# A change to a kernel

A Trainium2 kernel in raw Bass. Each change is traced through the code before it is run; then its result is given, and at the end why.

## The inputs

From the reference program:

~~~python
D_MODEL = 1024
BATCH = 1
SEQ = 256
DEPTH = 2
GRID_W = 64
CTX_LEN = 256
HEAD_DIM = 64
N_Q_HEADS = 8
N_KV_HEADS = 2
Q_PER_KV = N_Q_HEADS // N_KV_HEADS
ATTN_WIDTH = N_Q_HEADS * HEAD_DIM
KV_WIDTH = N_KV_HEADS * HEAD_DIM
N_FOURIER_GROUPS = 8
FOURIER_GROUP_DIM = 64
FOURIER_WIDTH = N_FOURIER_GROUPS * FOURIER_GROUP_DIM
MIX_WIDTH = ATTN_WIDTH + FOURIER_WIDTH
IN_WIDTH = ATTN_WIDTH + 2 * KV_WIDTH + FOURIER_WIDTH
WINDOW = 128
BLOCK = 128
FFN_HIDDEN = -(-8 * D_MODEL // (3 * 256)) * 256
ROPE_THETA = 10000.0
ROPE_PAIRS_PER_AXIS = HEAD_DIM // 4
RMS_EPS = 1e-6
N_MOD = 6
NEG_INF = -1e30
CHUNK = 64
D_RWKV = D_MODEL // 2
RWKV_HEAD = 64
RWKV_HEADS = D_RWKV // RWKV_HEAD
LORA_W = 64
LORA_A = 64
LORA_V = 32
LORA_G = 160
RWKV_GN_EPS = 64e-5
D_MLSTM = D_MODEL // 2
MLSTM_HEADS = 4
MLSTM_HEAD = D_MLSTM // MLSTM_HEADS
CONV_W = 4
MLSTM_NORM_EPS = 1e-5
D_FF = ((8 * D_MODEL // 3 + 255) // 256) * 256
NORM_EPS = 1e-6
HALF = 0.5
N_GATE = 2 * D_MODEL
def setup_inputs(seed=0):
    out = dict(first_inputs(seed))
    for name, value in second_inputs(seed + 1).items():
        if name != "x":
            out[name + "_2"] = value
    return out
def setup_inputs(seed=0):
    import zlib
    import numpy as np
    out = dict(_drawn_inputs(seed))
    spreads = {}
    factors = {'sink': 8.0,
     'rw_w_up_2': 4.106,
     'rw_a0_2': 3.311,
     'rw_k_k_2': 4.796,
     'rw_k_a_2': 2.863,
     'rw_gn_w_2': 3.502,
     'rw_gn_b_2': 7.171,
     'vres_bias_2': 62.32,
     'ml_conv_b_2': 8.0,
     'ml_i_bias_2': 64.0,
     'ml_norm_w_2': 3.248,
     'vres_down_2': 8.0,
     'vres_up_2': 8.0,
     'ffn2_norm_2': 3.263}
    for name, (base, spread) in spreads.items():
        noise = np.random.default_rng([zlib.crc32(name.encode()), seed]).standard_normal(out[name].shape)
        drawn = base * np.exp(spread * noise) if base else spread * noise
        out[name] = __import__('jax').numpy.asarray(drawn.astype(out[name].dtype))
    for name, factor in factors.items():
        out[name] = (out[name] * factor).astype(out[name].dtype)
    return out
~~~

## The kernel

This version passes the check below. Parts that the changes do not touch are left out, as marked.

~~~python
from contextlib import ExitStack
import numpy as np
import concourse.bass as bass
from concourse import mybir
F32 = mybir.dt.float32
F32R = mybir.dt.float32r
ALU = mybir.AluOpType
ACT = mybir.ActivationFunctionType
AX_X = mybir.AxisListType.X
P = 128
D = 1024
T = 256
KD = D // P
# ... lines 14 to 19 stand in the diff
CHUNK = 64
NC_ = T // CHUNK
UNITS = QT * NC_
RMS_EPS, GN_EPS, ML_EPS = 1e-6, 64e-5, 1e-5
# ... lines 24 to 42 left out
PIECES = 4
# ... lines 44 to 51 left out
LEVELS = [2, 4, 8, 16, 32]
# ... lines 53 to 67 left out
def constants():
# ... lines 69 to 82 left out
    norm = 1.0 / np.sqrt(T * HD)
# ... lines 84 to 109 left out
    c2 = dict(ident=np.eye(P), ones=np.ones((P, P)), headones=two, headsum=headsum.reshape(P, -1),
# ... lines 111 to 114 left out
              eps_rms=np.full((P, 1), RMS_EPS), eps_gn=np.full((P, 1), GN_EPS), eps_ml=np.full((P, 1), ML_EPS),
              one=np.ones((P, 1)), **{f"lev{m}": block(m) for m in LEVELS}, **{"self": self_})
# ... lines 117 to 124 left out
def program(nc, wa, wd, c1_in, c2_in, vec_in, small_in, four_in, x_in, ctx_in, out):
    with ExitStack() as ctx:
        def sb(name, *shape, dtype=F32):
            return ctx.enter_context(nc.sbuf_tensor(name, [P, *shape], dtype))
        def sem(name):
            return ctx.enter_context(nc.semaphore(name))
        ring_a = sb("ring_a", 2, 2, KD, P)
        ring_d = sb("ring_d", 2, KD, P)
        x = sb("x", KD, T)
# ... lines 134 to 139 stand in the diff
        c2 = sb("c2", C2_N)
        vec = sb("vec", V_N)
        mod = sb("mod", LAYERS * NMOD, 2)
        gain = sb("gain", LAYERS, 4, KD, 2)
        cs = sb("cs", KD, 2)
        omka = sb("omka", LAYERS * QT)
        ada_rows = sb("ada_rows", 2, 2 * P)
        vfirst = sb("vfirst", QT, T)
        h_hi, h_lo = (sb(n, KD, T, dtype=F32R) for n in ("h_hi", "h_lo"))
        t_hi, t_lo = (sb(n, 2, KD, P, dtype=F32R) for n in ("t_hi", "t_lo"))
        with nc.sbuf_tensor("work", [P, WORK], F32) as work:
# ... lines 151 to 155 left out
        ps = ctx.enter_context(nc.psum_tensor("ps", [P, 8, 512], F32))
        def const(name):
            return c2[:, C2[name][0]:C2[name][1]]
        def vcol(name, k):
            return vec[:, V[name][0] + k:V[name][0] + k + 1]
# ... lines 161 to 194 left out
        mix = work[:, shared:shared + KD * 2 * T].rearrange("p (a b) -> p a b", b=2 * T)
# ... lines 196 to 229 left out
        a_loaded = [sem("a_loaded0"), sem("a_loaded1")]
        d_loaded = [sem("d_loaded0"), sem("d_loaded1")]
        a_used, d_used = sem("a_used"), sem("d_used")
        early_loaded = [sem(f"early_loaded{i}") for i in range(ADA_EARLY)]
        in_loaded, vec_loaded, c2_loaded, const_loaded, small_loaded, out_stored = (
            sem(n) for n in ("in_loaded", "vec_loaded", "c2_loaded", "const_loaded", "small_loaded", "out_stored"))
        cs_ready, ada_early, ada_row, ada_turned, ada_free, gain_ready = (
            sem(n) for n in ("cs_ready", "ada_early", "ada_row", "ada_turned", "ada_free", "gain_ready"))
        onto_scaled, onto_part = sem("onto_scaled"), sem("onto_part")
        norm_sq, norm_sum, norm_rt, norm_rstd, norm_scaled, norm_out = (
            sem(n) for n in ("norm_sq", "norm_sum", "norm_rt", "norm_rstd", "norm_scaled", "norm_out"))
# ... lines 241 to 246 stand in the diff
        rope_rot, rope_sin, rope_cos, rope_out = (sem(n) for n in ("rope_rot", "rope_sin", "rope_cos", "rope_out"))
        fo_dft, fo_fu, fo_ch, fo_fm, fo_w, fo_out = (
            sem(n) for n in ("fo_dft", "fo_fu", "fo_ch", "fo_fm", "fo_w", "fo_out"))
        at_sc, at_s, at_mx, at_nm, at_exp, at_den, at_rd, at_pn, at_tr, at_pt, at_pv, at_o = (
            sem(f"at_{n}") for n in ("sc", "s", "mx", "nm", "exp", "den", "rd", "pn", "tr", "pt", "pv", "o"))
        z_zero, kab = sem("z_zero"), sem("kab")
        rw_v, rw_a, rw_p, vres_v, vres_a, vres_p, lev_v, lev_a, lev_p, lev_g, ch_v, ch_a, ch_p = (
            sem(n) for n in ("rw_v", "rw_a", "rw_p", "vres_v", "vres_a", "vres_p", "lev_v", "lev_a", "lev_p", "lev_g",
                             "ch_v", "ch_a", "ch_p"))
        ml_v, ml_a, ml_p = (sem(n) for n in ("ml_v", "ml_a", "ml_p"))
        mh_arg, mh_s, mh_em, mh_nd, mh_am, mh_pm, mh_ee, mh_ems, mh_dn, mh_abs, mh_rc, mh_h = (
            sem(f"mh_{n}") for n in ("arg", "s", "em", "nd", "am", "pm", "ee", "ems", "dn", "abs", "rc", "h"))
        t_hi_ready, t_half, t_even, t_done, t_free = (
            sem(n) for n in ("t_hi_ready", "t_half", "t_even", "t_done", "t_free"))
        br_ready, br_part, br_free = (sem(n) for n in ("br_ready", "br_part", "br_free"))
# ... lines 262 to 276 left out
        n_id = {}
        order = []
        for l in range(LAYERS):
            order += [("pre_mix", l, 0), ("pre_mix", l, 1)]
            order += [("post_mix", l, 0), ("pre_ffn", l, 0), ("post_ffn", l, 0)]
            if l == 0:
                order += [("post_mix", l, 1), ("pre_ffn", l, 1), ("post_ffn", l, 1)]
# ... lines 284 to 289 stand in the diff
            n_id[key] = i
            if key[0] == "pre_mix":
                n_two[key] = len(n_two)
            if key[0] in ("post_mix", "post_ffn"):
                onto_id[key] = len(onto_id)
        ffns = [(0, 0), (0, 1), (1, 0)] + [(2, 0), (3, 0), (4, 0), (5, 0)]
        a_dram_ffn = [A_B1[0] + PROJ1 + OUT1, A_B1[1] + PROJ1 + OUT1,
                      A_B2[0], A_B2[0] + FT + PROJ2 + BR2 + OUT2, A_B2[1], A_B2[1] + FT + PROJ2 + BR2 + OUT2]
# ... lines 298 to 338 left out
        def wait(eng, semaphore, value, i=None, step=2):
            if i is not None:
                eng.wait_ge(semaphore, i * step + value)
            elif value > 0:
                eng.wait_ge(semaphore, value)
# ... lines 344 to 353 left out
        def shift_of(l, part, which):
            return lambda k: mod[:, l * NMOD + part * KD + k, which:which + 1]
        def gain_of(l, i, which):
            return lambda k: gain[:, l, i, k, which:which + 1]
# ... lines 358 to 361 left out
        def _(sp):
# ... lines 363 to 370 left out
            for name, first, count, call in stages:
# ... lines 372 to 393 left out
                load_d(d0, d0 % 2, wd[dd], wait=call > 0)
                load_a(c0 + 2, c0 % 2, wa[first + 2])
                load_d(d0 + 1, (d0 + 1) % 2, wd[dd + 1], wait=call > 0)
# ... lines 397 to 405 left out
            sp.wait_ge(norm_out, n_id[("final", 0, 0)] + 1)
            sp.dma_start(out, nsq[:, :, :]).then_inc(out_stored, 16)
            sp.wait_ge(out_stored, 16)
        @block.gpsimd
        def _(pool):
            def rest_h(key):
                sid = split_id[key]
                for k in range(KD):
                    pool.wait_ge(hh_ready, sid * KD + k + 1)
                    nc.gpsimd.tensor_tensor(h_lo[:, k, :], nsq[:, k, :], h_hi[:, k, :].bitcast(F32), ALU.subtract)\
                        .then_inc(hl_ready if k < KD - 1 else norm_out, 1)
            for l, which in ((0, 0), (0, 1), (1, 0)):
                rest_h(("pre_ffn", l, which))
            pool.wait_ge(norm_out, n_id[("post_ffn", 1, 0)] + 1)
            pool.wait_ge(fo_out, 3 * QT)
            nc.gpsimd.memset(z[:, :, 0:1], 0.0).then_inc(z_zero, 1)
            for l in range(LAYERS):
# ... lines 423 to 425 left out
                def rest_t(t, i=None):
                    n, c = l * NT2 + t, chunk0[f"proj2{l}"] + t // 2
                    wait(pool, t_hi_ready, n + 1, i, 4)
                    for part in range(2):
                        k = slice(part * KD // 2, (part + 1) * KD // 2)
# ... lines 431 to 437 stand in the diff
                rest_t(2)
                with pool.Fori(0, NT2 // 4 - 1) as i:
                    for u in range(4):
# ... lines 441 to 447 stand in the diff
            act.dma_start(c2[:, :], c2_in).then_inc(c2_loaded, 16)
            act.dma_start(x[:, :, :], x_in).then_inc(in_loaded, 16)
            act.dma_start(xc, ctx_in).then_inc(in_loaded, 16)
            act.wait_ge(vec_loaded, 16)
            nc.scalar.activation(cs[:, :, :].rearrange("p k w -> p (k w)"),
                                 vec[:, V["c"][0]:V["c"][1]], ACT.Silu).then_inc(cs_ready, 1)
            def norm(key, src, call=None, ready=None, onto=None, first=None, also=None):
                n = n_id[key]
                if call is not None:
                    round_a(call, 0)
                if first is not None:
                    first()
                for i in range(PIECES):
                    k = slice(i * KD // PIECES, (i + 1) * KD // PIECES)
                    if ready is not None:
                        act.wait_ge(resid, PIECES * ready + i + 1)
                    if onto is not None and i < PIECES - 1:
                        act.wait_ge(onto_part, (PIECES - 1) * onto_id[onto] + i + 1)
                    elif onto is not None:
                        act.wait_ge(norm_out, n_id[onto] + 1)
                    nc.scalar.activation(nsq[:, k, :], src[:, k, :], ACT.Square).then_inc(norm_sq, 1)
                nc.scalar.activation(warm[:, n:n + 1], const("one"), ACT.Sqrt)
                if also is not None:
                    also()
                act.wait_ge(norm_sum, n + 1)
                if n:
                    act.wait_ge(norm_rstd, n)
                nc.scalar.activation(nrt[:, :], ps[:, 6, 0:T], ACT.Sqrt, bias=const("eps_rms"),
                                     scale=1.0 / D).then_inc(norm_rt, 1)
            def round_a(call, f, i=None):
                c, t = chunk0[f"ffn{call}"] + f, call * FT + f
                n = 16 * (c // 2 + 1)
                act.wait_ge(a_loaded[c % 2], n if i is None else i * 16 + n)
                wait(act, gu_done, t - 1, i)
                for part in range(2):
                    nc.scalar.copy(w_hi[:, f % 2, part], ring_a[:, c % 2, part]).then_inc(hi_a, 1)
            def round_d(call, f, i=None):
                d = call * FT + f
                n = 16 * (d // 2 + 1)
# ... lines 487 to 495 stand in the diff
                        gains, shift = modulated
# ... lines 497 to 510 stand in the diff
                        round_d(call, f + 1, i)
                tile(0)
                tile(1)
                with act.Fori(0, FT // 2 - 2) as i:
                    tile(2, i)
                    tile(3, i)
                tile(FT - 2)
                tile(FT - 1)
            def tile_ready(stage, i):
                if i % 2:
                    act.wait_ge(a_used, chunk0[stage] + i // 2 + 1)
# ... lines 522 to 539 left out
            def attention(call, l, which):
                n_keys = 2 * T if which == 0 else T
                def exps(u):
# ... lines 543 to 546 left out
                    nc.scalar.activation(probs[:, u % 2, 0:n_keys], s_sb[:, u % 2, 0:n_keys], ACT.Exp,
                                         bias=tiny[:, u % 2, 1:2], accum_out=tiny[:, u % 2, 2:3])
                    nc.scalar.activation(tiny[:, u % 2, 3:4], vcol("sink", l * 8 + h), ACT.Exp,
                                         bias=tiny[:, u % 2, 1:2]).then_inc(at_exp, 1)
# ... lines 551 to 589 left out
            for l in range(LAYERS):
# ... lines 591 to 593 left out
                for which in range(2):
# ... lines 595 to 598 left out
                    ins.then_inc(norm_out, 1)
# ... lines 600 to 616 left out
                for j in range(KD):
                    empty(f"out1{l}", j, mix[:, j, 0:n_q], slice(0, n_q))
                for which in ([0, 1] if l == 0 else [0]):
                    act.wait_ge(proj_free, tile0[f"out1{l}"] + KD)
                    norm(("post_mix", l, which), mix[:, :, token_cols(l, which)])
                    call = 2 * l + which
                    g0, g1 = fill(f"M{l}{which}")
# ... lines 624 to 640 stand in the diff
                    if t % 2 == 0:
                        wait(act, a_loaded[c % 2], 16 * (c // 2 + 1), i, 16)
# ... lines 643 to 649 stand in the diff
                else:
                    act.wait_ge(br_free, KD * l)
                def empty_t(t, i=None):
                    wait(act, t_done, l * NT2 + t + 1, i, 4)
                    to = z[:, t, 1:T + 1] if i is None else z[:, bass.ds(i * 4 + t, 1), 1:T + 1]
                    src = ps[:, 4 + t % 2, 0:T]
                    nc.scalar.activation(to, src if i is None else src.rearrange("p (a b) -> p a b", a=1), ACT.Copy)\
# ... lines 657 to 678 left out
                act.wait_ge(rw_v, RV.at("mix", l))
# ... lines 680 to 684 left out
                for j in range(QT):
                    ins = nc.scalar.activation(lw[:, j, :], ps[:, j // 2, j % 2 * T:j % 2 * T + T], ACT.Sigmoid,
                                               bias=vcol(f"w0{l}", j))
                ins.then_inc(rw_a, 1)
                act.wait_ge(rw_p, RP.at("la", l))
                for j in range(QT):
                    ins = nc.scalar.activation(aa[:, j, :], ps[:, 2 + j // 2, j % 2 * T:j % 2 * T + T], ACT.Sigmoid,
                                               bias=vcol(f"a0{l}", j))
# ... lines 693 to 698 left out
                if l:
                    act.wait_ge(vres_p, 1)
                    for j in range(QT):
                        ins = nc.scalar.activation(vg[:, j, :], ps[:, j // 2, j % 2 * T:j % 2 * T + T], ACT.Sigmoid,
                                                   bias=vcol("vbias1", j))
# ... lines 704 to 736 left out
                nc.scalar.activation(nsq[:, :, :], nsq[:, :, :], ACT.Silu).then_inc(ml_a, 1)
# ... lines 738 to 750 left out
                nc.scalar.activation(hN, hc, ACT.Square).then_inc(ml_a, 1)
                empty_gate(gates_at("mean", 1)[0])
                act.wait_ge(ml_p, MP.at("var", l))
                nc.scalar.activation(yb, ps[:, 2:4, :].rearrange("p a (b t) -> p (a b) t", t=T), ACT.Sqrt,
                                     bias=const("eps_ml"), scale=1.0 / P).then_inc(ml_a, 1)
# ... lines 756 to 774 left out
                nc.scalar.activation(small_y[:, 4, :], small_y[:, 3, :], ACT.Sqrt, bias=const("eps_gn"),
                                     scale=1.0 / HD).then_inc(rw_a, 1)
                act.wait_ge(rw_p, RP.at("yT", l))
                src = ps[0:64, 0:4, :].rearrange("p b (u c) -> p (b u) c", c=P)
                for h in range(2):
                    ins = nc.scalar.copy(units(tmp)[h * 64:h * 64 + 64, :, :], src[:, :, h * 64:h * 64 + 64])
# ... lines 781 to 789 stand in the diff
            dve.wait_ge(vec_loaded, 16)
            for l in range(LAYERS):
                ka0, ka1 = V[f"k_a{l}"]
                ins = nc.vector.tensor_scalar(omka[:, l * QT:(l + 1) * QT], vec[:, ka0:ka1], -1.0, 1.0,
                                              ALU.mult, ALU.add)
            ins.then_inc(kab, 1)
            b0 = V["b_ada"][0]
            def ada(g, i=None):
                u, at = g % 2, g * 2
                dve.wait_ge(ada_turned, g + 1 if i is None else i * 2 + (g + 1))
                to = slice(at, at + 2) if i is None else bass.ds(i * 4 + at, 2)
                bias = slice(b0 + at, b0 + at + 2) if i is None else bass.ds(i * 4 + (b0 + at), 2)
                nc.vector.tensor_tensor(
                    mod[:, to, :], ps[:, 4 + u, T:T + 4].rearrange("p (a b) -> p a b", b=2),
                    vec[:, bias][:, :, None].to_broadcast([P, 2, 2]), ALU.add).then_inc(ada_free, 1)
            def gains(done, chunks, which):
                dve.wait_ge(ada_free, chunks)
                parts = [(1, "pre_mix", 1.0), (2, "post_mix", 0.0), (4, "pre_ffn", 1.0), (5, "post_ffn", 0.0)]
                for l, i in which:
                    part, name, plus = parts[i]
# ... lines 810 to 815 left out
            def norm(key, src, gains, dst, shifted=False, onto=None, also=None):
                n = n_id[key]
                if n_two.get(key):
                    dve.wait_ge(norm_scaled, n_two[key] * KD)
                dve.wait_ge(norm_rt, n + 1)
                nc.vector.reciprocal(rstd[:, :], nrt[:, :]).then_inc(norm_rstd, 1)
                if also is not None:
                    also()
                dve.wait_ge(norm_rstd, n + 1)
                def scale(k):
                    return nc.vector.scalar_tensor_tensor(dst[:, k, :], src[:, k, :], gains(k), rstd[:, :],
                                                          ALU.mult, ALU.mult)
                if onto is not None:
                    m, step = onto_id[key], KD // PIECES
                    for i in range(PIECES + 1):
                        if i < PIECES:
                            for k in range(i * step, (i + 1) * step):
                                ins = scale(k)
                            ins.then_inc(onto_scaled, 1)
                        if i:
                            ks = slice((i - 1) * step, i * step)
                            dve.wait_ge(onto_scaled, PIECES * m + i)
                            nc.vector.tensor_tensor(onto[:, ks, :], onto[:, ks, :], dst[:, ks, :], ALU.add)\
                                .then_inc(onto_part if i < PIECES else norm_out, 1)
                    return
                for k in range(KD):
                    ins = scale(k)
                    if shifted:
# ... lines 844 to 862 stand in the diff
                    rest_a(call, 0)
                dve.wait_ge(norm_rt, n + 1)
                nc.vector.reciprocal(rstd[:, :], nrt[:, :]).then_inc(norm_rstd, 1)
                dve.wait_ge(norm_rstd, n + 1)
                for k in range(KD):
                    if gains is None:
                        ins = nc.vector.tensor_tensor(hn[:, k, :], src[:, k, :], rstd[:, :], ALU.mult)
                    else:
# ... lines 871 to 884 stand in the diff
                    wait(dve, hid_rounded, t + 1, i)
                    nc.vector.tensor_tensor(hid_lo[:, f % 2, :], hid[:, f % 2, :], hid_hi[:, f % 2, :].bitcast(F32),
                                            ALU.subtract).then_inc(hid_ready, 1)
                    if f + 2 < FT:
                        rest_a(call, f + 2, i)
                    if f + 1 < FT:
                        rest_d(call, f + 1, i)
                tile(0)
                tile(1)
                with dve.Fori(0, FT // 2 - 2) as i:
                    tile(2, i)
                    tile(3, i)
                tile(FT - 2)
                tile(FT - 1)
            def attention(call, l, which):
# ... lines 900 to 917 left out
                def normalise(u):
# ... lines 919 to 923 left out
                    nc.vector.reciprocal(tiny[:, r, 5:6], tiny[:, r, 4:5]).then_inc(at_rd, 1)
# ... lines 925 to 938 left out
            for l in range(LAYERS):
# ... lines 940 to 963 left out
                nc.vector.tensor_tensor(qr, raw[:, 1:5, 0:T], rtmp[:, 1:5, :], ALU.add).then_inc(rope_out, 1)
# ... lines 965 to 969 left out
                for which in ([0, 1] if l == 0 else [0]):
# ... lines 971 to 973 left out
                    dve.wait_ge(norm_out, n_id[("post_mix", l, which)] + 1)
                    g0, g1 = fill(f"M{l}{which}")
                    ada(g0)
                    dve.wait_ge(a_used, chunk0[f"ffn{2 * l + which}"])
# ... lines 978 to 981 left out
                    if l == 1:
                        gains(5, LAYERS * NMOD // 2, [(1, 3)])
                    ffn(2 * l + which)
                    dve.wait_ge(ffn_out, 2 * l + which + 1)
                    norm(("post_ffn", l, which), mixed, gain_of(l, 3, which), hn, onto=res)
            def per_channel(name, l):
# ... lines 988 to 1004 stand in the diff
                norm_split(("mix", l, 0), x, None, per_channel("mix", l))
                zr, zk, zv = (z[:, a:a + QT, 1:T + 1] for a in (R0, K0, V0))
                p0 = l * NT2
                dve.wait_ge(t_free, p0 + MIXED)
                nc.vector.tensor_tensor(diff, z[:, 0:MIXED, 0:T], z[:, 0:MIXED, 1:T + 1], ALU.subtract)\
# ... lines 1010 to 1032 left out
                else:
                    dve.wait_ge(vres_a, 1)
                    nc.vector.tensor_tensor(e1, vfirst[:, :, :], zv, ALU.subtract).then_inc(vres_v, 1)
# ... lines 1036 to 1038 left out
                    nc.vector.tensor_tensor(zv, zv, e1, ALU.add).then_inc(vres_v, 1)
# ... lines 1040 to 1193 left out
                for c in range(NC_):
# ... lines 1195 to 1211 left out
                    if c:
                        dve.wait_ge(ch_v, CV.at("nu", step))
                        nc.vector.tensor_tensor(state[:, (c + 1) % 2], sp_, sdec, ALU.add).then_inc(ch_v, 1)
# ... lines 1215 to 1224 left out
                nc.vector.tensor_tensor(units(yy), yps, wide_stat(1), ALU.add).then_inc(rw_v, 1)
# ... lines 1226 to 1230 left out
                nc.vector.reciprocal(stat(5), stat(4)).then_inc(rw_v, 1)
# ... lines 1232 to 1239 left out
                nc.vector.tensor_tensor(tmp, tmp, bon, ALU.add).then_inc(rw_v, 1)
# ... lines 1241 to 1243 left out
                for n in range(KD):
                    r = l * KD + n
                    if n % 2:
                        dve.wait_ge(a_used, chunk0[f"br{l}"] + n // 2 + 1)
                    else:
                        dve.wait_ge(br_ready, r // 2 + 1)
                    nc.vector.tensor_tensor(umix[:, n, :], ps[:, 4 + n % 2, 0:T], gate_a[:, n, :], ALU.mult)\
                        .then_inc(br_part, 1)
                    nc.vector.tensor_tensor(xs[:, n % 2, :], ps[:, 4 + n % 2, T:2 * T], gate_b[:, n, :], ALU.mult)\
# ... lines 1253 to 1269 stand in the diff
            ones, ident = const("ones"), const("ident")
            def chunk_here(c, slot, i=None):
                n = 16 * (c // 2 + 1)
                pe.wait_ge(a_loaded[slot], n if i is None else i * 16 + n)
# ... lines 1274 to 1298 left out
            def norm(key):
                n = n_id[key]
                if n:
                    pe.wait_ge(norm_rt, n)
                for k in range(KD):
                    pe.wait_ge(norm_sq, PIECES * n + k * PIECES // KD + 1)
                    mm = nc.tensor.matmul(ps[:, 6, 0:T], ones, nsq[:, k, :], start=(k == 0), stop=(k == KD - 1))
                mm.then_inc(norm_sum, 1)
            def split_product(out, parts, start, stop):
                hi, lo, to_hi, to_lo = parts
                nc.tensor.matmul(out, hi, to_hi, start=start, stop=False, skip_group_check=True)
                nc.tensor.matmul(out, hi, to_lo, start=False, stop=False, skip_group_check=True)
                return nc.tensor.matmul(out, lo, to_hi, start=False, stop=stop, skip_group_check=True)
            def split_here(key, k):
                if k < KD - 1:
# ... lines 1314 to 1325 stand in the diff
                            split_here(key, k)
                        for part in range(2):
                            mm = split_product(ps[:, 4 + f % 2, part * T:part * T + T],
                                               (w_hi[:, f % 2, part, k, :], w_lo[:, f % 2, part, k, :],
                                                h_hi[:, k, :], h_lo[:, k, :]),
                                               start=(k == 0 and part == 0), stop=(k == KD - 1))
                    mm.then_inc(gu_done, 1)
                def down(f, i=None):
                    d = d0 + f
                    wait(pe, d_used, d + 1, i)
                    wait(pe, hid_ready, d + 1, i)
                    for n in range(KD):
                        mm = split_product(ps[:, n // 2, n % 2 * T:n % 2 * T + T],
                                           (d_hi[:, f % 2, n, :], d_lo[:, f % 2, n, :],
                                            hid_hi[:, f % 2, :], hid_lo[:, f % 2, :]),
# ... lines 1341 to 1346 stand in the diff
                    for u in range(2):
                        gate_up(2 + u, i)
                        down(1 + u, i)
                down(FT - 1)
            def tile_done(mm, stage, i):
                mm.then_inc(a_used if i % 2 else proj_ready, 1)
# ... lines 1353 to 1450 left out
            for l in range(LAYERS):
# ... lines 1452 to 1459 left out
                pe.wait_ge(norm_out, n_id[("pre_mix", l, 1)] + 1)
# ... lines 1461 to 1485 left out
                for which in ([0, 1] if l == 0 else [0]):
# ... lines 1487 to 1490 left out
                    else:
                        pe.wait_ge(hid_mul, FT)
# ... lines 1493 to 1495 left out
                    norm(("pre_ffn", l, which))
                    ada_turn(g1)
                    pe.wait_ge(ada_free, g1 + 1)
                    ffn(2 * l + which, ("pre_ffn", l, which))
# ... lines 1500 to 1507 stand in the diff
                    if part == 0:
                        wait(pe, t_half, p0 + t + 1, i, 4)
                    elif last_of_chunk(t):
                        wait(pe, a_used, c0 + t // 2 + 1, i, 2)
                    else:
                        wait(pe, t_even, l * ((NT2 - 1) // 2) + t // 2 + 1, i, 2)
                def tile(t, i=None, bank=4):
                    wait(pe, t_free, p0 + t - 1, i, 4)
# ... lines 1516 to 1751 left out
                for n in range(KD):
# ... lines 1753 to 1758 left out
                    branch(n, 0).then_inc(a_used if n % 2 else br_ready, 1)
                for n in range(KD // 2):
                    c = chunk0[f"out2{l}"] + n
                    chunk_here(c, c % 2)
                    for i in range(2):
                        for k in range(KD):
                            if n == 0 and i == 0:
                                pe.wait_ge(br_free, l * KD + k + 1)
# ... lines 1767 to 1774 stand in the diff
    return w.reshape(k // P, P, n // P, P).transpose(2, 1, 0, 3)
def chunks_of(tiles):
    if len(tiles) % 2:
        tiles = np.concatenate([tiles, np.zeros_like(tiles[:1])])
# ... lines 1779 to 1782 left out
def lay_out(a):
# ... lines 1784 to 1795 left out
    for l in range(LAYERS):
        w = a["w_in_2"][l]
        at = 0
        part = {}
# ... lines 1800 to 1811 left out
        up = a["vres_up_2"][l - 1] if l else zeros(32, 512)
# ... lines 1813 to 1856 left out
~~~

## The check

Each version is built for the chip and then run in the instruction-level simulator with its race detector on. The run must end, and the outputs must be finite and agree with the reference within bounds. A version can fail by a data race, a semaphore race, a deadlock, NaN or inf, wrong values, a read of memory that it has not written, or a refusal by the build. The simulator fills memory that was never written with NaN and refuses most reads of bytes that still belong to an earlier tile.

## Change 1, to the kernel above

~~~diff
--- before.py
+++ after.py
@@ -14,6 +14,7 @@
 LAYERS = 2
 FFN = 2816
 FT = FFN // P
+LATE_FROM = 3
 NMOD = 6 * KD
 HD = 64
 QT = 4
@@ -134,6 +135,7 @@
         nsq = sb("nsq", KD, T)
         nrt = sb("nrt", T)
         rstd = sb("rstd", T)
+        gu = sb("gu", 2, 2 * T)
         warm = sb("warm", 32)
         sg = sb("sg", 2, T)
         hid = sb("hid", 2, T)
@@ -241,6 +243,7 @@
         proj_ready, proj_free = sem("proj_ready"), sem("proj_free")
         hi_a, hi_d, v_ready, hh_ready, hl_ready = (
             sem(n) for n in ("hi_a", "hi_d", "v_ready", "hh_ready", "hl_ready"))
+        gu_scaled = sem("gu_scaled")
         gu_done, dn_done, sg_ready, hid_mul, hid_rounded, hid_ready, ffn_out = (
             sem(n) for n in ("gu_done", "dn_done", "sg_ready", "hid_mul", "hid_rounded", "hid_ready", "ffn_out"))
         resid = sem("resid")
@@ -284,6 +287,7 @@
         for l in range(LAYERS):
             order += [("ffn1", l, 0), ("mix", l, 0), ("ffn2", l, 0)]
         order.append(("final", 0, 0))
+        v_id = {key: i for i, key in enumerate(k for k in order if k[0] in ("pre_ffn", "mix"))}
         split_id = {key: i for i, key in enumerate(k for k in order if k[0] in ("pre_ffn", "ffn1", "mix", "ffn2"))}
         n_two, onto_id = {}, {}
         for i, key in enumerate(order):
@@ -431,7 +435,6 @@
                         done = t_half if part == 0 else a_used if last_of_chunk(t) else t_even
                         nc.gpsimd.tensor_tensor(t_lo[:, t % 2, k], ring_a[:, c % 2, t % 2, k],
                                                 t_hi[:, t % 2, k].bitcast(F32), ALU.subtract).then_inc(done, 1)
-                rest_h(("ffn1", l, 0))
                 rest_t(0)
                 rest_h(("mix", l, 0))
                 rest_t(1)
@@ -441,7 +444,6 @@
                         rest_t(3 + u, i)
                 for t in range(NT2 - 4, NT2):
                     rest_t(t)
-                rest_h(("ffn2", l, 0))
         @block.scalar
         def _(act):
             act.dma_start(vec[:, :], vec_in).then_inc(vec_loaded, 16)
@@ -487,9 +489,32 @@
                 act.wait_ge(d_loaded[d % 2], n if i is None else i * 16 + n)
                 wait(act, dn_done, d - 1, i)
                 nc.scalar.copy(d_hi[:, f % 2], ring_d[:, d % 2]).then_inc(hi_d, 1)
-            def round_h(sid, modulated=None):
+            def late_norm(key, call, ready=None, onto=None, ring_waits=False):
+                n = n_id[key]
+                for i in range(PIECES):
+                    if i == (PIECES - 1 if ring_waits else 0):
+                        round_a(call, 0)
+                    if ready is not None:
+                        act.wait_ge(resid, PIECES * ready + i + 1)
+                    elif i < PIECES - 1:
+                        act.wait_ge(onto_part, (PIECES - 1) * onto_id[onto] + i + 1)
+                    else:
+                        act.wait_ge(norm_out, n_id[onto] + 1)
+                    for k in range(i * KD // PIECES, (i + 1) * KD // PIECES):
+                        nc.scalar.activation(h_hi[:, k, :], x[:, k, :], ACT.Identity, scale=vcol(f"{key[0]}{key[1]}", k))\
+                            .then_inc(hh_ready, 1)
+                for i in range(PIECES):
+                    k = slice(i * KD // PIECES, (i + 1) * KD // PIECES)
+                    nc.scalar.activation(nsq[:, k, :], x[:, k, :], ACT.Square).then_inc(norm_sq, 1)
+                nc.scalar.activation(warm[:, n:n + 1], const("one"), ACT.Sqrt)
+                round_a(call, 1)
+                act.wait_ge(norm_sum, n + 1)
+                act.wait_ge(norm_rstd, n)
+                nc.scalar.activation(nrt[:, :], ps[:, 6, 0:T], ACT.Sqrt, bias=const("eps_rms"),
+                                     scale=1.0 / D).then_inc(norm_rt, 1)
+            def round_h(key, modulated=None):
                 for k in range(KD):
-                    act.wait_ge(v_ready, sid * KD + k + 1)
+                    act.wait_ge(v_ready, v_id[key] * KD + k + 1)
                     if modulated is None:
                         nc.scalar.copy(h_hi[:, k, :], nsq[:, k, :]).then_inc(hh_ready, 1)
                     else:
@@ -497,14 +522,19 @@
                         nc.scalar.activation(nsq[:, k, :], hn[:, k, :], ACT.Identity, scale=gains(k), bias=shift(k))
                         nc.scalar.activation(h_hi[:, k, :], hn[:, k, :], ACT.Identity, scale=gains(k), bias=shift(k))\
                             .then_inc(hh_ready, 1)
-            def ffn(call):
-                round_a(call, 1)
+            def ffn(call, late=False):
+                if not late:
+                    round_a(call, 1)
                 round_d(call, 0)
                 def tile(f, i=None):
                     t = call * FT + f
-                    wait(act, gu_done, t + 1, i)
+                    if late:
+                        wait(act, gu_scaled, t + 1 - LATE_FROM * FT, i)
+                    else:
+                        wait(act, gu_done, t + 1, i)
                     wait(act, hid_mul, t - 1, i)
-                    nc.scalar.activation(sg[:, f % 2, :], ps[:, 4 + f % 2, 0:T], ACT.Silu).then_inc(sg_ready, 1)
+                    gate = gu[:, f % 2, 0:T] if late else ps[:, 4 + f % 2, 0:T]
+                    nc.scalar.activation(sg[:, f % 2, :], gate, ACT.Silu).then_inc(sg_ready, 1)
                     if f + 2 < FT:
                         round_a(call, f + 2, i)
                     if f + 1 < FT:
@@ -624,17 +654,15 @@
                     ada(g0)
                     norm(("pre_ffn", l, which), x[:, :, :] if which == 0 else xc, call, onto=("post_mix", l, which),
                          also=lambda: ada(g1))
-                    round_h(split_id[("pre_ffn", l, which)], (gain_of(l, 2, which), shift_of(l, 3, which)))
+                    round_h(("pre_ffn", l, which), (gain_of(l, 2, which), shift_of(l, 3, which)))
                     ffn(call)
                     act.wait_ge(dn_done, (call + 1) * FT)
                     acc = ps[:, 0:4, :].rearrange("p a (b t) -> p (a b) t", t=T)
                     norm(("post_ffn", l, which), acc, also=lambda: nc.scalar.copy(
                         mix[:, :, token_cols(l, which)], acc).then_inc(ffn_out, 1))
             for l in range(LAYERS):
-                norm(("ffn1", l, 0), x[:, :, :], 3 + 2 * l, ready=3 * l - 1 if l else None,
-                     onto=None if l else ("post_ffn", 1, 0))
-                round_h(split_id[("ffn1", l, 0)])
-                ffn(3 + 2 * l)
+                late_norm(("ffn1", l, 0), 3 + 2 * l, ready=3 * l - 1 if l else None, onto=None if l else ("post_ffn", 1, 0))
+                ffn(3 + 2 * l, late=True)
                 c0 = chunk0[f"proj2{l}"]
                 def round_t(t, i=None):
                     n, c = l * NT2 + t, c0 + t // 2
@@ -643,7 +671,7 @@
                     wait(act, t_done, n - 1, i, 4)
                     nc.scalar.copy(t_hi[:, t % 2], ring_a[:, c % 2, t % 2]).then_inc(t_hi_ready, 1)
                 norm(("mix", l, 0), x[:, :, :], ready=3 * l, first=lambda: round_t(0))
-                round_h(split_id[("mix", l, 0)])
+                round_h(("mix", l, 0))
                 round_t(1)
                 if l == 0:
                     act.wait_ge(z_zero, 1)
@@ -781,9 +809,8 @@
                 ins.then_inc(rw_a, 1)
                 empty_gate(gates_at("y", 1)[0])
                 act.wait_ge(br_free, (l + 1) * KD)
-                norm(("ffn2", l, 0), x[:, :, :], 4 + 2 * l, ready=3 * l + 1)
-                round_h(split_id[("ffn2", l, 0)])
-                ffn(4 + 2 * l)
+                late_norm(("ffn2", l, 0), 4 + 2 * l, ready=3 * l + 1, ring_waits=True)
+                ffn(4 + 2 * l, late=True)
             norm(("final", 0, 0), x[:, :, :], ready=3 * LAYERS - 1)
         @block.vector
         def _(dve):
@@ -844,19 +871,37 @@
                         ins.then_inc(norm_scaled, 1)
                 if not shifted:
                     ins.then_inc(norm_out, 1)
-            def rest_a(call, f, i=None):
+            def rest_a(call, f, i=None, parts=(0, 1)):
                 c, t = chunk0[f"ffn{call}"] + f, call * FT + f
-                for part in range(2):
+                for part in parts:
                     n = 2 * t + part + 1
                     dve.wait_ge(hi_a, n if i is None else i * 4 + n)
                     ins = nc.vector.tensor_tensor(w_lo[:, f % 2, part], ring_a[:, c % 2, part],
                                                   w_hi[:, f % 2, part].bitcast(F32), ALU.subtract)
-                ins.then_inc(a_used, 1)
+                if 1 in parts:
+                    ins.then_inc(a_used, 1)
             def rest_d(call, f, i=None):
                 d = call * FT + f
                 wait(dve, hi_d, d + 1, i)
                 nc.vector.tensor_tensor(d_lo[:, f % 2], ring_d[:, d % 2], d_hi[:, f % 2].bitcast(F32), ALU.subtract)\
                     .then_inc(d_used, 1)
+            def late_split(key, call, before=None, ring_waits=False):
+                if not ring_waits:
+                    rest_a(call, 0)
+                for k in range(KD):
+                    if ring_waits and k % 2 == 0:
+                        if k == KD - 2:
+                            rest_a(call, 0, parts=(0,))
+                        before(k // 2)
+                        if k == KD - 2:
+                            rest_a(call, 0, parts=(1,))
+                    elif before is not None and k % 2 == 0:
+                        for i in ([0, 1] if k == 0 else [k // 2 + 1] if k // 2 + 1 < PIECES else []):
+                            before(i)
+                    dve.wait_ge(hh_ready, split_id[key] * KD + k + 1)
+                    nc.vector.scalar_tensor_tensor(h_lo[:, k, :], x[:, k, :], vcol(f"{key[0]}{key[1]}", k),
+                                                   h_hi[:, k, :].bitcast(F32), ALU.mult, ALU.subtract)\
+                        .then_inc(hl_ready if k < KD - 1 else norm_out, 1)
             def norm_split(key, src, call=None, gains=None):
                 n, sid = n_id[key], split_id[key]
                 if call is not None:
@@ -871,14 +916,25 @@
                         ins = nc.vector.scalar_tensor_tensor(nsq[:, k, :], src[:, k, :], gains(k), rstd[:, :],
                                                              ALU.mult, ALU.mult)
                     ins.then_inc(v_ready, 1)
-            def ffn(call):
+            def ffn(call, late=None):
                 rest_a(call, 1)
                 rest_d(call, 0)
+                if late is not None:
+                    dve.wait_ge(norm_rt, n_id[late] + 1)
+                    nc.vector.reciprocal(rstd[:, :], nrt[:, :]).then_inc(norm_rstd, 1)
+                    dve.wait_ge(norm_rstd, n_id[late] + 1)
                 def tile(f, i=None):
                     t = call * FT + f
+                    up = ps[:, 4 + f % 2, T:2 * T]
+                    if late is not None:
+                        up = gu[:, f % 2, T:2 * T]
+                        wait(dve, gu_done, t + 1, i)
+                        nc.vector.tensor_tensor(gu[:, f % 2, :].rearrange("p (a t) -> p a t", t=T),
+                                                ps[:, 4 + f % 2, :].rearrange("p (a t) -> p a t", t=T),
+                                                rstd[:, :][:, None, :].to_broadcast([P, 2, T]), ALU.mult)\
+                            .then_inc(gu_scaled, 1)
                     wait(dve, sg_ready, t + 1, i)
-                    nc.vector.tensor_tensor(hid[:, f % 2, :], sg[:, f % 2, :], ps[:, 4 + f % 2, T:2 * T], ALU.mult)\
-                        .then_inc(hid_mul, 1)
+                    nc.vector.tensor_tensor(hid[:, f % 2, :], sg[:, f % 2, :], up, ALU.mult).then_inc(hid_mul, 1)
                     wait(dve, hid_mul, t + 1, i)
                     wait(dve, dn_done, t - 1, i)
                     nc.vector.tensor_copy(hid_hi[:, f % 2, :], hid[:, f % 2, :]).then_inc(hid_rounded, 1)
@@ -988,17 +1044,21 @@
                 return lambda k: vcol(f"{name}{l}", k)
             def v(name, l):
                 dve.wait_ge(rw_v, RV.at(name, l))
+            def half_onto(b):
+                xx = x[:, 2 * b:2 * b + 2, :]
+                nc.vector.scalar_tensor_tensor(xx, ps[:, b, :].rearrange("p (a t) -> p a t", t=T), 0.5, xx,
+                                               ALU.mult, ALU.add).then_inc(resid, 1)
             def half_onto_x():
                 for b in range(PIECES):
-                    xx = x[:, 2 * b:2 * b + 2, :]
-                    nc.vector.scalar_tensor_tensor(xx, ps[:, b, :].rearrange("p (a t) -> p a t", t=T), 0.5, xx,
-                                                   ALU.mult, ALU.add).then_inc(resid, 1)
+                    half_onto(b)
             def wide(bank):
                 return ps[:, bank:bank + 2, :].rearrange("p a (b t) -> p (a b) t", t=T)
             dve.wait_ge(norm_out, n_id[("post_ffn", 1, 0)] + 1)
             for l in range(LAYERS):
-                norm_split(("ffn1", l, 0), x, 3 + 2 * l, per_channel("ffn1", l))
-                ffn(3 + 2 * l)
+                if l:
+                    dve.wait_ge(dn_done, (3 + 2 * l) * FT)
+                late_split(("ffn1", l, 0), 3 + 2 * l, half_onto if l else None)
+                ffn(3 + 2 * l, late=("ffn1", l, 0))
                 dve.wait_ge(dn_done, (4 + 2 * l) * FT)
                 half_onto_x()
                 dve.wait_ge(resid, PIECES * (3 * l + 1))
@@ -1253,17 +1313,16 @@
                         .then_inc(br_part, 1)
                     dve.wait_ge(br_part, 2 * r + 2)
                     nc.vector.tensor_tensor(umix[:, n, :], umix[:, n, :], xs[:, n % 2, :], ALU.add).then_inc(br_free, 1)
-                for n in range(KD // 2):
+                def mixed_onto(n):
                     dve.wait_ge(a_used, chunk0[f"out2{l}"] + n + 1)
                     xx = x[:, 2 * n:2 * n + 2, :]
                     nc.vector.tensor_tensor(xx, xx, ps[:, n, :].rearrange("p (a b) -> p a b", b=T), ALU.add)\
                         .then_inc(resid, 1)
-                dve.wait_ge(resid, PIECES * (3 * l + 2))
-                norm_split(("ffn2", l, 0), x, 4 + 2 * l, per_channel("ffn2", l))
-                ffn(4 + 2 * l)
-                dve.wait_ge(dn_done, (5 + 2 * l) * FT)
-                half_onto_x()
-                dve.wait_ge(resid, PIECES * (3 * l + 3))
+                late_split(("ffn2", l, 0), 4 + 2 * l, mixed_onto, ring_waits=True)
+                ffn(4 + 2 * l, late=("ffn2", l, 0))
+            dve.wait_ge(dn_done, (3 + 2 * LAYERS) * FT)
+            half_onto_x()
+            dve.wait_ge(resid, PIECES * 3 * LAYERS)
             norm(("final", 0, 0), x, lambda k: vcol("final", k), nsq)
         @block.tensor
         def _(pe):
@@ -1314,12 +1373,14 @@
                     pe.wait_ge(hl_ready, split_id[key] * (KD - 1) + k + 1)
                 else:
                     pe.wait_ge(norm_out, n_id[key] + 1)
-            def ffn(call, key):
+            def ffn(call, key, late=False):
                 c0, d0 = chunk0[f"ffn{call}"], call * FT
                 def gate_up(f, i=None):
                     c, t = c0 + f, d0 + f
                     wait(pe, a_used, c + 1, i)
-                    if f >= 2 or call:
+                    if f >= 2 and late:
+                        wait(pe, gu_scaled, t - 1 - LATE_FROM * FT, i)
+                    elif f >= 2 or call:
                         wait(pe, hid_mul, t - 1, i)
                     for k in range(KD):
                         if f == 0:
@@ -1341,6 +1402,8 @@
                                            start=(f == 0 and n % 2 == 0), stop=(f == FT - 1))
                     mm.then_inc(dn_done, 1)
                 gate_up(0)
+                if late:
+                    norm(key)
                 gate_up(1)
                 down(0)
                 with pe.Fori(0, (FT - 2) // 2) as i:
@@ -1500,8 +1563,7 @@
                     norm(("post_ffn", l, which))
             heads = [(slice(0, 64), 0), (slice(64, 128), 1)]
             for l in range(LAYERS):
-                norm(("ffn1", l, 0))
-                ffn(3 + 2 * l, ("ffn1", l, 0))
+                ffn(3 + 2 * l, ("ffn1", l, 0), late=True)
                 norm(("mix", l, 0))
                 p0, c0 = l * NT2, chunk0[f"proj2{l}"]
                 def tile_here(t, part, i=None):
@@ -1767,8 +1829,7 @@
                             mm = nc.tensor.matmul(ps[:, n, i * T:(i + 1) * T], ring_a[:, c % 2, i, k, :], umix[:, k, :],
                                                   start=(k == 0), stop=(k == KD - 1))
                     mm.then_inc(a_used, 1)
-                norm(("ffn2", l, 0))
-                ffn(4 + 2 * l, ("ffn2", l, 0))
+                ffn(4 + 2 * l, ("ffn2", l, 0), late=True)
             norm(("final", 0, 0))
 def tiles_of(w):
     k, n = w.shape
~~~

### Trace

1. The diff, in order.
- `LATE_FROM = 3`; SBUF `gu` [P, 2, 2T] fp32, 4096 bytes per partition; semaphore `gu_scaled`; `v_id` numbers only `pre_ffn` and `mix`.
- Pool loses `rest_h` for `ffn1` and `ffn2`.
- ACT gains `late_norm` (h_hi from x, then squares into nsq, then sqrt); `round_h` takes a key; the late `tile` reads gu.
- DVE: `rest_a` gets `parts`; `late_split` writes h_lo; the late `ffn` forms rstd and scales banks 4/5 into gu; `half_onto` and `mixed_onto` are interleaved by piece; the closing residual moves after the loop.
- PE: `norm(key)` moves behind `gate_up(0)`; `gate_up` waits on `gu_scaled`.

2. Algebra. `late_norm` writes `x * vcol` to h_hi, and DVE writes `x * vcol - h_hi` to h_lo. The product is linear and rstd depends only on the token column, held alike on all partitions because bank 6 is a product with `ones`. Scaling both 256-column halves by `rstd[:, None, :]` before Silu gives the normalised result. The column `f"{key[0]}{key[1]}"` is the one `per_channel("ffn1", l)` names.

3. Operands. The gu write has output [P,2,T] in SBUF, one PSUM input and one SBUF input; the Trainium skill on PSUM allows one tensor input from PSUM on VectorE. The new h_hi and h_lo instructions use SBUF fp32 or f32r views of full partition height. The space total cannot be formed, since `WORK` and others are left out.

4. Can the late start deadlock? ACT runs `round_a(call,0)`, eight h_hi, four squares, `round_a(call,1)`, `norm_sum`, sqrt, then `round_d(call,0)`. DVE runs `rest_a(call,0)`, eight h_lo, `rest_a(call,1)`, `rest_d(call,0)`, then `norm_rt`. PE runs `gate_up(0)`, norm, `gate_up(1)`. `rest_d` needs `round_d`, which follows the sqrt; the sqrt needs PE's norm, which needs `gate_up(0)`; that needs `a_used` c+1 and the eighth `norm_out`, both made by DVE before `rest_d`. `round_a(call,1)` waits gu_done ≥ call*FT, all earlier tiles. The previous reciprocal gives norm_rstd ≥ n. The graph has no cycle.

5. The `ring_waits` path in ffn2. ACT: resid 4(3l+1)+1 to +3 with k=0..5, then `round_a`, then +4 with k=6,7. DVE: k=0 `before(0)`, k=2 `before(1)`, k=4 `before(2)`, k=6 `rest_a` part 0, `before(3)`, part 1. At k=6 part 0 needs one `hi_a`, issued by ACT after k=5 with no further DVE help; its ring slot is freed once out2 chunk 2 is used. Could the DVE increment of `a_used` satisfy `mixed_onto(3)`, which waits chunk0+4? Only part 1 increments, and it follows that wait, so PE's four come first.

6. `half_onto` at l=1. DVE waits dn_done ≥ 5*FT, calls 0 to 4. k=0 runs pieces 0 and 1, k=2 piece 2, k=4 piece 3, k=6 none. ACT waits 8+i+1, and resid stands at 8 beforehand (4 from ffn1, 4 from out2). `rest_a(5,0)` comes before these, but ACT's matching `round_a` is at i=0 before its resid wait. The final value is 4*6=24, and dn_done waits 7*FT for seven calls. Counts agree.

7. Is x read stale by DVE, given that the Trainium skill on VectorE says consecutive ops do not make a read-after-write safe? `late_split` waits `hh_ready` for k, which ACT raises after the resid of that piece, raised by the write. The removed resid wait in ffn2 is therefore replaced piece by piece.

8. gu life. Tile f writes gu[f%2] after gu_done t+1. Tile f-2's Silu read finished before sg_ready t-1, and tile f-1 on DVE waited for sg_ready t. The up half was read by the product that DVE waited for with hid_mul t-1. The read of `up` in this tile follows sg_ready t+1, which ACT raises after gu_scaled, so the write has landed.

9. Banks 4/5. Call 3, f=2: gu_scaled ≥ 66+2-1-66 = 1, tile 0 scaled. In the loop, f=2 with i=5 waits 11, tile 10 of that call scaled. Call 4, f=2: 88+2-1-66 = 23. f=0 and f=1 use hid_mul ≥ t-1: for f=0 tile FT-2 of the previous call, bank 4; for f=1 tile FT-1, bank 5. In ffn2 the branch reads of 4/5 also matter: PE's out2 waits br_free for each k first, and PE runs in program order. Calls 3 to 6 are all late, so `gu_scaled` counts without a gap.

10. Banks 0 to 3. `gate_up(0)` starts while DVE reads them, but touches only bank 4, and the norm only 6. `down(0)` waits hid_ready, which DVE raises after all its residual pieces. No bank meets two engines.

11. h_hi, h_lo and nsq reuse. `round_a(call,0)` alone covers gu_done only to call*FT-1, leaving the last tile open. ACT's first h_hi write also waits resid (after dn_done of the whole call) or, for call 3, onto_part, which follows the post_ffn norm and ACT's own dn_done wait. DVE's h_lo follows hh_ready. nsq squares come after all resid waits, and ACT had waited for the earlier norm_sum; in ffn2, br_free too.

12. rstd. The reciprocal follows norm_rt n+1 and precedes the first scaling through norm_rstd n+1. Earlier readers are on DVE and have chained waits between. nrt is overwritten only after norm_rstd n.

13. Mixed incrementers. `hl_ready` gets 7 per split, and `norm_out` one, now from DVE for ffn1 and ffn2 and from Pool for mix. Pool's mix begins on `hh_ready` of mix, which follows ffn1's completion; DVE's ffn2 follows PE's use of mix. `v_ready` is raised only by `norm_split`, now for `pre_ffn` and `mix`: v_id 0 to 4 matches.

14. Removed Pool blocks. `rest_t(0)` of l=1 can be reached earlier, but waits t_hi_ready NT2+1, and ACT raises it after its last `empty_gate` of l=0, which waits t_done for the earlier user of the slot. The z memset keeps its waits.

15. Weighing. The riskiest new access is DVE reading x right after its own residual write, closed by `dve.wait_ge(hh_ready, ...)`; next is the refill of banks 4/5, closed by `wait(pe, gu_scaled, t - 1 - LATE_FROM * FT, i)`. What remains is the unseen space total and the left-out SP loads. The forecast is a pass.

Verdict before the run: it passes the check (chance of passing: 85 in 100).

### Result

The version passed the check. It also gave the right result on a Trainium2 chip.

## Why change 1 passed

A near version failed with a semaphore race:

~~~text
SemaphoreRace: DVE (I-5276) increments semaphore 104:a_used from 180 to 181 and is not ordered after SP (I-635)'s wait for it >= 180, which can be met by PE (I-11698) (incremented it to 180) and also by this update: on hardware the wait may pass after either.
~~~

From that version to this one:

~~~diff
--- before.py
+++ after.py
@@ -490,8 +490,9 @@
                 wait(act, dn_done, d - 1, i)
                 nc.scalar.copy(d_hi[:, f % 2], ring_d[:, d % 2]).then_inc(hi_d, 1)
-            def late_norm(key, call, ready=None, onto=None):
-                round_a(call, 0)
+            def late_norm(key, call, ready=None, onto=None, ring_waits=False):
                 n = n_id[key]
                 for i in range(PIECES):
+                    if i == (PIECES - 1 if ring_waits else 0):
+                        round_a(call, 0)
                     if ready is not None:
                         act.wait_ge(resid, PIECES * ready + i + 1)
@@ -809,5 +810,5 @@
                 empty_gate(gates_at("y", 1)[0])
                 act.wait_ge(br_free, (l + 1) * KD)
-                late_norm(("ffn2", l, 0), 4 + 2 * l, ready=3 * l + 1)
+                late_norm(("ffn2", l, 0), 4 + 2 * l, ready=3 * l + 1, ring_waits=True)
                 ffn(4 + 2 * l, late=True)
             norm(("final", 0, 0), x[:, :, :], ready=3 * LAYERS - 1)
@@ -871,12 +872,13 @@
                 if not shifted:
                     ins.then_inc(norm_out, 1)
-            def rest_a(call, f, i=None):
+            def rest_a(call, f, i=None, parts=(0, 1)):
                 c, t = chunk0[f"ffn{call}"] + f, call * FT + f
-                for part in range(2):
+                for part in parts:
                     n = 2 * t + part + 1
                     dve.wait_ge(hi_a, n if i is None else i * 4 + n)
                     ins = nc.vector.tensor_tensor(w_lo[:, f % 2, part], ring_a[:, c % 2, part],
                                                   w_hi[:, f % 2, part].bitcast(F32), ALU.subtract)
-                ins.then_inc(a_used, 1)
+                if 1 in parts:
+                    ins.then_inc(a_used, 1)
             def rest_d(call, f, i=None):
                 d = call * FT + f
@@ -884,8 +886,15 @@
                 nc.vector.tensor_tensor(d_lo[:, f % 2], ring_d[:, d % 2], d_hi[:, f % 2].bitcast(F32), ALU.subtract)\
                     .then_inc(d_used, 1)
-            def late_split(key, call, before=None):
-                rest_a(call, 0)
+            def late_split(key, call, before=None, ring_waits=False):
+                if not ring_waits:
+                    rest_a(call, 0)
                 for k in range(KD):
-                    if before is not None and k % 2 == 0:
+                    if ring_waits and k % 2 == 0:
+                        if k == KD - 2:
+                            rest_a(call, 0, parts=(0,))
+                        before(k // 2)
+                        if k == KD - 2:
+                            rest_a(call, 0, parts=(1,))
+                    elif before is not None and k % 2 == 0:
                         for i in ([0, 1] if k == 0 else [k // 2 + 1] if k // 2 + 1 < PIECES else []):
                             before(i)
@@ -1310,5 +1319,5 @@
                     nc.vector.tensor_tensor(xx, xx, ps[:, n, :].rearrange("p (a b) -> p a b", b=T), ALU.add)\
                         .then_inc(resid, 1)
-                late_split(("ffn2", l, 0), 4 + 2 * l, mixed_onto)
+                late_split(("ffn2", l, 0), 4 + 2 * l, mixed_onto, ring_waits=True)
                 ffn(4 + 2 * l, late=("ffn2", l, 0))
             dve.wait_ge(dn_done, (3 + 2 * LAYERS) * FT)
~~~

The riskiest spot is `a_used`, which both PE and DVE raise: PE once per out2 chunk, DVE in `rest_a`.

`mixed_onto(3)` waits for `chunk0[f"out2{l}"] + n + 1`. With the message's numbers, DVE's update from 180 to 181 belongs to chunk 180, the first ffn2 chunk, and PE's update to 180 closes the last out2 chunk, 179.

In the near version `late_split` called `rest_a(call, 0)` before any `mixed_onto`. Chunk 180 uses the slot that chunk 178 left, so by the printed counts DVE needed nothing from PE's fourth update. DVE could supply the 180th increment, and SP's wait, likely the one guarding the refill of chunk 179's slot, could pass while PE still read that chunk. The rule behind the message: an update that can also meet the wait must be ordered after it or after the increments that it counted.

Here `parts=(0,)` raises nothing, `before(k // 2)` at k = 6 waits for 180, and only then does `parts=(1,)` run `ins.then_inc(a_used, 1)`. PE's four updates therefore come first. ACT's later `round_a(call, 0)` matches this order. The overwrite of chunk 179 on a chip: not run.

The trace in hindsight. Step 5 decided it: part 1's increment follows the wait for chunk0+4, so PE's four come first. It tested `mixed_onto(3)` only; SP's wait at the same count closes by the same line, though the step does not say so. Step 4's "the eighth `norm_out`" is false: a split raises seven `hl_ready` and one `norm_out`, at k = 7; step 13 has it right. These counts recompute: 1, 11 and 23 for `gu_scaled`, 24 for `resid`, five `v_id` keys. Step 15's open doubts, the space total and the unprinted SP loads, rested on left-out lines; the run settles both for this version.

To carry over. When work that raises a shared counting semaphore moves to another place in an engine's order, check that every wait at a lower or equal count still needs the other engine's updates, including waits on the loading queue.
